# Modulation-vector reduction as one ones-matmul with a diagonal pick on the vector engine, and a new order of softmax statistics in the attention loop

A Trainium2 kernel in raw Bass, reviewed for correctness before it was run.

## The reference

~~~python
import math
import jax
import jax.numpy as jnp
from jax import lax
import numpy as np
D_MODEL = 1024
BATCH = 1
SEQ = 512
DEPTH = 2
GRID_W = 64
CTX_LEN = 256
POOL_W = 256
POOL_WINDOWS = (2, 4, 8, 16)
POOL_GROUP = POOL_W // len(POOL_WINDOWS)
CONV_W = 256
CONV_K = 31
DIFF_W = 256
DIFF_HEADS = 4
DIFF_DH = DIFF_W // (2 * DIFF_HEADS)
NA_W = 256
NA_HEADS = 4
NA_DH = NA_W // NA_HEADS
NA_ROWS = 8
NA_COLS = 16
D_MIX = POOL_W + CONV_W + DIFF_W + NA_W
D_FF = 2816
N_MOD = 9
ROPE_BASE = 10000.0
EPS = 1e-6
LN_EPS = 1e-5
Q_BLOCK = 128
NEG_INF = -1e30
OFF_POOL = 0
OFF_CONV = OFF_POOL + POOL_W
OFF_DIFF = OFF_CONV + 2 * CONV_W
OFF_NA = OFF_DIFF + 3 * DIFF_W
D_IN = OFF_NA + 3 * NA_W
kernel_name = "hybrid_parallel_mixer_dit_block"
def rmsnorm(x, g):
    xf = x.astype(jnp.float32)
    y = xf * lax.rsqrt(jnp.mean(xf * xf, axis=-1, keepdims=True) + EPS)
    return (y * g.astype(jnp.float32)).astype(x.dtype)
def layernorm(x, g, b):
    xf = x.astype(jnp.float32)
    mu = jnp.mean(xf, axis=-1, keepdims=True)
    var = jnp.mean(jnp.square(xf - mu), axis=-1, keepdims=True)
    y = (xf - mu) * lax.rsqrt(var + LN_EPS)
    return (y * g.astype(jnp.float32) + b.astype(jnp.float32)).astype(x.dtype)
def modulate_in(x, g, shift, scale):
    return rmsnorm(x, g) * (1 + scale) + shift
def swiglu(y, w_in, w_out):
    a, gt = jnp.split(y @ w_in, 2, axis=-1)
    return (jax.nn.silu(a) * gt) @ w_out
def axial_rope(x, n):
    dh = x.shape[-1]
    half = dh // 2
    nf = half // 2
    inv = jnp.power(ROPE_BASE, -jnp.arange(nf, dtype=jnp.float32) / nf)
    t = jnp.arange(n)
    out = []
    for pos, seg in ((t // GRID_W, x[..., :half]), (t % GRID_W, x[..., half:])):
        ang = pos.astype(jnp.float32)[:, None] * inv[None, :]
        cos = jnp.cos(ang).astype(x.dtype)
        sin = jnp.sin(ang).astype(x.dtype)
        s1, s2 = seg[..., :nf], seg[..., nf:]
        out += [s1 * cos - s2 * sin, s2 * cos + s1 * sin]
    return jnp.concatenate(out, axis=-1)
def pool_mixer(u, pool_w, pool_scale):
    n = u.shape[1]
    uf = u.astype(jnp.float32)
    cs = jnp.concatenate([jnp.zeros_like(uf[:, :1]), jnp.cumsum(uf, axis=1)], axis=1)
    t = jnp.arange(n)
    outs = []
    for gi, w in enumerate(POOL_WINDOWS):
        sl = slice(gi * POOL_GROUP, (gi + 1) * POOL_GROUP)
        lo = jnp.clip(t - w // 2, 0, n)
        hi = jnp.clip(t + w - w // 2, 0, n)
        csg = cs[..., sl]
        mean = (csg[:, hi] - csg[:, lo]) / (hi - lo).astype(jnp.float32)[None, :, None]
        d = (mean - uf[..., sl]).astype(u.dtype)
        outs.append(d @ pool_w[gi])
    return jnp.concatenate(outs, axis=-1) * pool_scale
def conv_module(u, dw, dw_b, ln_g, ln_b, pw, pw_b):
    a, g = jnp.split(u, 2, axis=-1)
    h = a * jax.nn.sigmoid(g)
    h = lax.conv_general_dilated(h, dw[:, None, :].astype(h.dtype), window_strides=(1,),
                                 padding=[(CONV_K // 2, CONV_K // 2)],
                                 dimension_numbers=('NWC', 'WIO', 'NWC'),
                                 feature_group_count=CONV_W) + dw_b
    h = jax.nn.silu(layernorm(h, ln_g, ln_b))
    return h @ pw + pw_b
def diff_attend(q, k, v, lam):
    b, h2, nq, _ = q.shape
    s = jnp.einsum('bhqd,bhkd->bhqk', q, k).astype(jnp.float32)
    p = jax.nn.softmax(s, axis=-1).reshape(b, h2 // 2, 2, nq, k.shape[2])
    w = p[:, :, 0] - lam * p[:, :, 1]
    return jnp.einsum('bhqk,bhkd->bhqd', w.astype(v.dtype), v)
def diff_mixer(zl, zc, lam_params, subln_g, li, need_ctx):
    b, n, _ = zl.shape
    lam_init = 0.8 - 0.6 * math.exp(-0.3 * li)
    lp = lam_params.astype(jnp.float32)
    lam = jnp.exp(jnp.sum(lp[0] * lp[1])) - jnp.exp(jnp.sum(lp[2] * lp[3])) + lam_init
    scale = DIFF_DH ** -0.5
    def split(z):
        m = z.shape[1]
        q = z[..., :DIFF_W].reshape(b, m, 2 * DIFF_HEADS, DIFF_DH).transpose(0, 2, 1, 3)
        k = z[..., DIFF_W:2 * DIFF_W].reshape(b, m, 2 * DIFF_HEADS, DIFF_DH).transpose(0, 2, 1, 3)
        v = z[..., 2 * DIFF_W:].reshape(b, m, DIFF_HEADS, 2 * DIFF_DH).transpose(0, 2, 1, 3)
        return q, k, v
    ql, kl, vl = split(zl)
    qc, kc, vc = split(zc)
    ql = axial_rope(ql, n) * scale
    kl = axial_rope(kl, n)
    k_all = jnp.concatenate([kl, kc], axis=2)
    v_all = jnp.concatenate([vl, vc], axis=2)
    nb = n // Q_BLOCK
    qb = ql.reshape(b, 2 * DIFF_HEADS, nb, Q_BLOCK, DIFF_DH).transpose(2, 0, 1, 3, 4)
    ob = lax.map(lambda qi: diff_attend(qi, k_all, v_all, lam), qb)
    ol = ob.transpose(1, 2, 0, 3, 4).reshape(b, DIFF_HEADS, n, 2 * DIFF_DH)
    def post(o):
        o = rmsnorm(o, subln_g) * (1 - lam_init)
        return o.transpose(0, 2, 1, 3).reshape(b, o.shape[2], DIFF_W)
    out_l = post(ol)
    out_c = post(diff_attend(qc * scale, kc, vc, lam)) if need_ctx else None
    return out_l, out_c
def na_mixer(zl, zc, rpb, need_ctx):
    b, n, _ = zl.shape
    rows = n // GRID_W
    kr = min(NA_ROWS, rows)
    scale = NA_DH ** -0.5
    def split(z):
        m = z.shape[1]
        q, k, v = (z[..., i * NA_W:(i + 1) * NA_W].reshape(b, m, NA_HEADS, NA_DH).transpose(0, 2, 1, 3)
                   for i in range(3))
        return q * scale, k, v
    ql, kl, vl = split(zl)
    qc, kc, vc = split(zc)
    grid = lambda t: t.reshape(b, NA_HEADS, rows, GRID_W, NA_DH)
    r = jnp.arange(rows)
    r_idx = jnp.clip(r - kr // 2, 0, rows - kr)[:, None] + jnp.arange(kr)[None, :]
    kb = grid(kl)[:, :, r_idx]
    vb = grid(vl)[:, :, r_idx]
    col = jnp.arange(GRID_W)
    c0 = jnp.clip(col - NA_COLS // 2, 0, GRID_W - NA_COLS)
    c_valid = (col[None, :] >= c0[:, None]) & (col[None, :] < c0[:, None] + NA_COLS)
    dr = r_idx - r[:, None] + (NA_ROWS - 1)
    dc = jnp.clip(col[None, :] - col[:, None], 1 - NA_COLS, NA_COLS - 1) + (NA_COLS - 1)
    bias = rpb[:, dr[:, None, :, None], dc[None, :, None, :]].astype(jnp.float32)
    qg = grid(ql)
    s_loc = jnp.einsum('bhrqd,bhrjkd->bhrqjk', qg, kb).astype(jnp.float32) + bias[None]
    s_loc = jnp.where(c_valid[:, None, :], s_loc, NEG_INF)
    s_ctx = jnp.einsum('bhrqd,bhcd->bhrqc', qg, kc).astype(jnp.float32)
    n_loc = kr * GRID_W
    s = jnp.concatenate([s_loc.reshape(b, NA_HEADS, rows, GRID_W, n_loc), s_ctx], axis=-1)
    p = jax.nn.softmax(s, axis=-1)
    p_loc = p[..., :n_loc].reshape(b, NA_HEADS, rows, GRID_W, kr, GRID_W).astype(vl.dtype)
    p_ctx = p[..., n_loc:].astype(vl.dtype)
    o = jnp.einsum('bhrqjk,bhrjkd->bhrqd', p_loc, vb) + jnp.einsum('bhrqc,bhcd->bhrqd', p_ctx, vc)
    merge = lambda t: t.transpose(0, 2, 1, 3).reshape(b, t.shape[2], NA_W)
    out_l = merge(o.reshape(b, NA_HEADS, n, NA_DH))
    out_c = None
    if need_ctx:
        pc = jax.nn.softmax(jnp.einsum('bhqd,bhkd->bhqk', qc, kc).astype(jnp.float32), axis=-1)
        out_c = merge(jnp.einsum('bhqk,bhkd->bhqd', pc.astype(vc.dtype), vc))
    return out_l, out_c
def token_mixer(yl, yc, lp, li, need_ctx):
    zl = yl @ lp['w_in']
    zc = yc @ lp['w_in']
    conv_args = (lp['conv_dw'], lp['conv_dw_b'], lp['conv_ln_g'], lp['conv_ln_b'], lp['conv_pw'], lp['conv_pw_b'])
    pool_l = pool_mixer(zl[..., OFF_POOL:OFF_CONV], lp['pool_w'], lp['pool_scale'])
    conv_l = conv_module(zl[..., OFF_CONV:OFF_DIFF], *conv_args)
    diff_l, diff_c = diff_mixer(zl[..., OFF_DIFF:OFF_NA], zc[..., OFF_DIFF:OFF_NA],
                                lp['diff_lambda'], lp['diff_subln_g'], li, need_ctx)
    na_l, na_c = na_mixer(zl[..., OFF_NA:], zc[..., OFF_NA:], lp['na_rpb'], need_ctx)
    out_l = jnp.concatenate([pool_l, conv_l, diff_l, na_l], axis=-1) @ lp['w_out']
    out_c = None
    if need_ctx:
        pool_c = pool_mixer(zc[..., OFF_POOL:OFF_CONV], lp['pool_w'], lp['pool_scale'])
        conv_c = conv_module(zc[..., OFF_CONV:OFF_DIFF], *conv_args)
        out_c = jnp.concatenate([pool_c, conv_c, diff_c, na_c], axis=-1) @ lp['w_out']
    return out_l, out_c
def trunk_layer(xl, xc, c, c_ctx, lp, li, need_ctx):
    b = c.shape[0]
    ml_all = (jax.nn.silu(c) @ lp['w_mod'] + lp['b_mod']).reshape(b, 1, N_MOD, D_MODEL)
    ml = [ml_all[:, :, i] for i in range(N_MOD)]
    mc = (jax.nn.silu(c_ctx) @ lp['w_mod'] + lp['b_mod']).reshape(N_MOD, D_MODEL)
    g = lp['g_norm']
    f_in, f_out = lp['ffn_in'], lp['ffn_out']
    xl = xl + 0.5 * ml[2] * swiglu(modulate_in(xl, g[0], ml[0], ml[1]), f_in[0], f_out[0])
    xc = xc + 0.5 * mc[2] * swiglu(modulate_in(xc, g[0], mc[0], mc[1]), f_in[0], f_out[0])
    ol, oc = token_mixer(modulate_in(xl, g[1], ml[3], ml[4]), modulate_in(xc, g[1], mc[3], mc[4]), lp, li, need_ctx)
    xl = xl + ml[5] * ol
    xl = xl + 0.5 * ml[8] * swiglu(modulate_in(xl, g[2], ml[6], ml[7]), f_in[1], f_out[1])
    if need_ctx:
        xc = xc + mc[5] * oc
        xc = xc + 0.5 * mc[8] * swiglu(modulate_in(xc, g[2], mc[6], mc[7]), f_in[1], f_out[1])
    return xl, xc
def setup_inputs(seed: int = 0) -> dict:
    key = jax.random.key(seed)
    ks = jax.random.split(key, 23)
    nrm = lambda k, shape, s: jax.random.normal(k, shape, jnp.float32) * s
    L, D = DEPTH, D_MODEL
    return {
        'x': nrm(ks[0], (BATCH, SEQ, D), 1.0),
        'c': nrm(ks[1], (BATCH, D), 1.0),
        'ctx': nrm(ks[2], (BATCH, CTX_LEN, D), 1.0),
        'c_ctx': nrm(ks[3], (D,), 1.0),
        'w_mod': nrm(ks[4], (L, D, N_MOD * D), 0.5 * D ** -0.5),
        'b_mod': nrm(ks[5], (L, N_MOD * D), 0.02),
        'g_norm': 1.0 + nrm(ks[6], (L, 3, D), 0.1),
        'ffn_in': nrm(ks[7], (L, 2, D, 2 * D_FF), D ** -0.5),
        'ffn_out': nrm(ks[8], (L, 2, D_FF, D), D_FF ** -0.5),
        'w_in': nrm(ks[9], (L, D, D_IN), D ** -0.5),
        'w_out': nrm(ks[10], (L, D_MIX, D), D_MIX ** -0.5),
        'pool_w': nrm(ks[11], (L, len(POOL_WINDOWS), POOL_GROUP, POOL_GROUP), POOL_GROUP ** -0.5),
        'pool_scale': 1.0 + nrm(ks[12], (L, POOL_W), 0.1),
        'conv_dw': nrm(ks[13], (L, CONV_K, CONV_W), CONV_K ** -0.5),
        'conv_dw_b': nrm(ks[14], (L, CONV_W), 0.02),
        'conv_ln_g': 1.0 + nrm(ks[15], (L, CONV_W), 0.1),
        'conv_ln_b': nrm(ks[16], (L, CONV_W), 0.02),
        'conv_pw': nrm(ks[17], (L, CONV_W, CONV_W), CONV_W ** -0.5),
        'conv_pw_b': nrm(ks[18], (L, CONV_W), 0.02),
        'diff_lambda': nrm(ks[19], (L, 4, DIFF_DH), 0.1),
        'diff_subln_g': 1.0 + nrm(ks[20], (L, 2 * DIFF_DH), 0.1),
        'na_rpb': nrm(ks[21], (L, NA_HEADS, 2 * NA_ROWS - 1, 2 * NA_COLS - 1), 0.1),
        'g_final': 1.0 + nrm(ks[22], (D,), 0.1),
    }
def reference(x, c, ctx, c_ctx, w_mod, b_mod, g_norm, ffn_in, ffn_out, w_in, w_out, pool_w, pool_scale,
              conv_dw, conv_dw_b, conv_ln_g, conv_ln_b, conv_pw, conv_pw_b, diff_lambda, diff_subln_g,
              na_rpb, g_final):
    xl, xc = x, ctx
    for li in range(DEPTH):
        lp = {
            'w_mod': w_mod[li], 'b_mod': b_mod[li], 'g_norm': g_norm[li],
            'ffn_in': ffn_in[li], 'ffn_out': ffn_out[li], 'w_in': w_in[li], 'w_out': w_out[li],
            'pool_w': pool_w[li], 'pool_scale': pool_scale[li],
            'conv_dw': conv_dw[li], 'conv_dw_b': conv_dw_b[li], 'conv_ln_g': conv_ln_g[li],
            'conv_ln_b': conv_ln_b[li], 'conv_pw': conv_pw[li], 'conv_pw_b': conv_pw_b[li],
            'diff_lambda': diff_lambda[li], 'diff_subln_g': diff_subln_g[li], 'na_rpb': na_rpb[li],
        }
        xl, xc = trunk_layer(xl, xc, c, c_ctx, lp, li, li < DEPTH - 1)
    return rmsnorm(xl, g_final)
_drawn_inputs = setup_inputs
def setup_inputs(seed=0):
    import zlib
    import numpy as np
    out = dict(_drawn_inputs(seed))
    spreads = {}
    factors = {'pool_scale': 2.944,
     'conv_dw_b': 8.0,
     'conv_ln_g': 3.703,
     'conv_ln_b': 23.158,
     'conv_pw_b': 8.0,
     'diff_lambda': 5.851,
     'diff_subln_g': 3.66,
     'na_rpb': 45.157}
    for name, (base, spread) in spreads.items():
        noise = np.random.default_rng([zlib.crc32(name.encode()), seed]).standard_normal(out[name].shape)
        drawn = base * np.exp(spread * noise) if base else spread * noise
        out[name] = jnp.asarray(drawn.astype(out[name].dtype))
    for name, factor in factors.items():
        out[name] = (out[name] * factor).astype(out[name].dtype)
    return out
~~~

## The kernel before

This version passed the check below.

Parts that the change does not touch are left out, as marked.

~~~python
import math
import numpy as np
import concourse.bass as bass
from concourse import mybir
F32 = mybir.dt.float32
F32R = mybir.dt.float32r
ALU = mybir.AluOpType
ACT = mybir.ActivationFunctionType
AX_X = mybir.AxisListType.X
P = 128
D = 1024
LAYERS = 2
LAT = 512
CTX = 256
TOK = LAT + CTX
DC = D // P
F = 2816
FC = F // P
FG = FC // 2
N_MOD = 9
GRID_W = 64
GRID_H = LAT // GRID_W
NA_COLS = 16
RPB_R = 15
RPB_C = 31
CONV_K = 31
HALO = CONV_K // 2
W = 256
WC = W // P
HEADS = 4
DH = 64
DIFF_DH = 32
EPS = 1e-6
LN_EPS = 1e-5
POOL_WINDOWS = (2, 4, 8, 16)
RPB_PAD = 64
LAG = (4, 5)
CONV_A, CONV_G, POOL_U, DIFF_Q, DIFF_K, DIFF_V, NA_Q, NA_K, NA_V = range(0, 18, 2)
Z_UNITS = 18
Z_COLUMNS = [W, 2 * W, 0, 3 * W, 4 * W, 5 * W, 6 * W, 7 * W, 8 * W]
MOD_COLS = 256
MOD_BLOCKS = N_MOD * D // MOD_COLS
MOD_ALL = LAYERS * MOD_BLOCKS
MOD_STEPS = 2 * DC
MOD_FIRST = 2 * D // MOD_COLS
CONV_LEN = HALO + LAT + HALO + CTX + HALO
CONV_OUT = LAT + HALO + CTX
CONV_LAT = slice(0, LAT)
CONV_CTX = slice(LAT + HALO, CONV_OUT)
PPAD = 8
POOL_LEN = PPAD + LAT + PPAD + CTX + PPAD
# ... lines 52 to 59 left out
def plan_phases():
    out, unit = [], 0
    def add(name, layer, half, group, pairs, kc, tokens):
        nonlocal unit
        p = Phase(name, layer, half, group, pairs, kc, tokens, unit)
# ... lines 65 to 79 left out
PHASES = plan_phases()
# ... lines 81 to 87 left out
MOD_PLAN = plan_mod_blocks()
# ... lines 89 to 98 left out
def attention_steps(with_ctx):
    out = []
    for h in range(HEADS):
        tiles = [(t, False) for t in range(LAT // P)] + [(t, True) for t in range(CTX // P)] * with_ctx
        out += [("diff", h, (t,), c, n == len(tiles) - 1) for n, (t, c) in enumerate(tiles)]
    for h in range(HEADS):
        tiles = [((0, 1), False), ((2, 3), False)] + [((0, 1), True)] * with_ctx
        out += [("na", h, t, c, n == len(tiles) - 1) for n, (t, c) in enumerate(tiles)]
    return out
def value_steps(with_ctx):
    lengths = [0] * (2 * HEADS)
    for kind, h, *_ in attention_steps(with_ctx):
        lengths[h + HEADS * (kind == "na")] += 1
    return [min(4, n) for n in lengths[1:]] + [1]
def z_segments(layer):
    if layer < LAYERS - 1:
        return [(0, 1, TOK), (1, 2, TOK), (2, Z_UNITS // 2 - 1, TOK), (Z_UNITS // 2 - 1, Z_UNITS // 2, TOK)]
    return [(0, 1, LAT), (1, 2, LAT), (2, DIFF_K // 2, LAT), (DIFF_K // 2, NA_Q // 2, TOK),
            (NA_Q // 2, NA_K // 2, LAT), (NA_K // 2, NA_V // 2, TOK), (NA_V // 2, Z_UNITS // 2, TOK)]
SEMAPHORES = [
    *(f"mod_first{b}" for b in range(MOD_FIRST)), "qk_hi", "qk_lo", "stacked0", "stacked1", "cond", "x_in", "first_step", "mod_rounded", "mod_parts",
    "inputs", "mixer_consts", "const_rows",
    "raw_loaded0", "raw_loaded1", "split_hi", "split_lo", "unit_done", "slot_free0", "slot_free1",
    "mod_raw", "mod_sum", "mod_vec", "cond_silu", "mod_step",
    "hidden_hi", "hidden_lo", "square", "sum_squares", "norm_sum", "norm_sqrt", "rstd",
    "early_done", "updated", "normed0", "normed1", "affine", "y_hi", "y_lo", "scale_ready", "gates_ready",
    "rope_tables", "rope_step", "rope_done", "lam_in", "lam_exp", "lam_step", "lam_ready",
    "zeros", "conv_u", "conv_acc", "conv_mean", "conv_cent", "conv_sq", "conv_var", "conv_sqrt",
    "conv_rstd", "conv_norm", "conv_act", "conv_pw", "conv_out",
    "pool_step", "pool_tables", "pool_d", "pool_mm", "pool_out", "mixer_weights", "blocks_zero",
    "v_turned", "v_ready0", "v_ready1", "band_raw", "band_step", "band_ready",
    "scores", "neg_max", "exp", "stat", "sums_inverted", "probs", "half_scaled", "turned", "probs_t", "pv", "head_out",
    "head_sq", "head_sum", "head_sqrt", "head_rstd", "head_norm", "final", "out_stored",
]
class Tally:
    def __init__(self, engine, sems):
# ... lines 135 to 143 left out
def trunk(nc, xT, cond, w_mod, b_mod, gains, g_final, w_up, w_down, w_in, w_out, pool_w, conv_pw,
          conv_vec, conv_taps, lam_in, subln, rpb, consts, rope, pool_inv, masks, out):
    sems = {name: nc.alloc_semaphore(name) for name in SEMAPHORES}
    cursor = [((nc.sbuf_base + 31) // 32) * 32]
    def place(name, shape, dtype=F32, at=None):
        size = 4 * int(np.prod(shape[1:]))
        at = (at + 31) // 32 * 32 if at is not None else None
        if at is None:
            at = cursor[0]
            cursor[0] = at + (size + 31) // 32 * 32
        return nc.alloc_sbuf_tensor_at(name, shape, dtype, offset=at)
    x = place("x", [P, DC, TOK])
    raw = [place(f"w_raw{s}", [P, FG, P]) for s in range(2)]
    w_hi = [place(f"w_hi{s}", [P, FG, P], F32R) for s in range(2)]
    w_lo = [place(f"w_lo{s}", [P, FG, P], F32R) for s in range(2)]
    at_mod = cursor[0]
    mod_raw = place("mod_raw", [P, DC, MOD_COLS])
    rope_t = place("rope_t", [P, 4, LAT], at=at_mod)
    at_acc = cursor[0]
    mod_acc = place("mod_acc", [P, 2, MOD_COLS])
    mod_lo = place("mod_lo", [P, 2, MOD_COLS], F32R, at=at_acc)
    mod_hi = place("mod_hi", [P, 2, MOD_COLS], F32R)
    mod_vec = place("mod_vec", [P, 2, LAYERS * N_MOD * DC])
    mod_bias = place("mod_bias", [P, 1, LAYERS * N_MOD * DC])
    gain = place("gain", [P, LAYERS * 3, DC])
    gain_f = place("gain_f", [P, DC])
    cvec = place("cvec", [P, 2, DC])
    cact = place("cact", [P, 2, DC])
    scale1 = place("scale1", [P, 2, DC])
    gates = place("gates", [P, 2, DC])
    eps_t = place("eps_t", [P, 2])
    ones = place("ones", [P, P])
    one_r = place("one_r", [P, 2], F32R)
    ident = place("ident", [P, P])
    pairsum = place("pairsum", [P, P])
    backward = place("backward", [P, P])
    mask = place("mask", [P, 2, GRID_W])
    cvecs = place("cvecs", [P, LAYERS, 5, WC])
    ctaps = place("ctaps", [P, LAYERS, WC, CONV_K])
    sub_g = place("sub_g", [P, LAYERS])
    lam_rows = place("lam_rows", [P, LAYERS, 4, DIFF_DH])
    lam = place("lam", [P, 8])
    nmax = place("nmax", [P, 4])
    esum = place("esum", [P, 4])
    rsum = place("rsum", [P, 4])
    nrsum = place("nrsum", [P, 4])
    act_buf = place("act_buf", [P, TOK])
    hid_buf = place("hid_buf", [P, TOK])
    at_sq = cursor[0]
    sq = [place(f"sq{s}", [P, TOK]) for s in range(2)]
    at_rstd = cursor[0]
    rstd = place("rstd", [P, POOL_LEN])
    at_ssq = cursor[0]
    ssq = place("ssq", [P, TOK])
    pw_sb = place("pw_sb", [P, WC, W], at=at_ssq)
    pool_sb = place("pool_sb", [P, WC, P], at=at_ssq + 4 * WC * W)
    at_y = cursor[0]
    y_hi = place("y_hi", [P, DC, TOK], F32R)
    y_lo = place("y_lo", [P, DC, TOK], F32R)
    at_h = cursor[0]
    h_hi = place("h_hi", [P, FG, TOK], F32R)
    h_lo = place("h_lo", [P, FG, TOK], F32R)
# ... lines 206 to 222 left out
    bands.append(place("band3", [P, RPB_R - 1, GRID_W], at=at_h + 4 * DIFF_Q * TOK))
    qk_lo = place("qk_lo", [P, 4, TOK], F32R, at=at_h + DIFF_Q * chunk)
    qk_hi = [place(f"qk_hi{i}", [P, TOK], F32R, at=at)
             for i, at in enumerate((at_probs1, at_h + NA_V * chunk, at_probs1 + chunk, at_h + (NA_V + 1) * chunk))]
    places = [(at_mod, at_mod + chunk, at_probs1 + 2 * chunk, at_probs1 + 3 * chunk),
              (at_sq, at_sq + chunk, at_rstd, at_ssq),
              (at_mod, at_mod + chunk, at_h + (DIFF_V + 1) * chunk, at_h + DIFF_K * chunk)]
    places.append(places[1])
    stacks = [[place(f"stack{h}{i}", [P, TOK], F32R, at=at) for i, at in enumerate(tiles)] for h, tiles in enumerate(places)]
    mixed = [z[:, POOL_U, :], z[:, POOL_U + 1, :], z[:, 0, :], z[:, 2, :],
             z[:, DIFF_V, :], z[:, DIFF_V + 1, :], z[:, NA_V, :], z[:, NA_V + 1, :]]
    ps = nc.alloc_psum_tensor("ps", [P, 8 * 512], F32)
    slot = [ps[:, 0:1024], ps[:, 1024:2048]]
    turn = ps[:, 2048:3072]
    outs = ps[:, 3072:4096]
    mod_ps = ps[:, 3072:3080].rearrange("p (t c n) -> p t c n", t=2, c=2)
    mod_start_ps = ps[:, 3072:3072 + 4 * DC].rearrange("p (c t) -> p c t", t=2)
    slot_free = ["slot_free0", "slot_free1"]
    raw_loaded = ["raw_loaded0", "raw_loaded1"]
    def spans(tokens):
        return ((0, LAT), (LAT, TOK)) if tokens == TOK else ((0, LAT),)
    def halves(tokens):
        return ((0, LAT, 0), (LAT, TOK, 1)) if tokens == TOK else ((0, LAT // 2, 0), (LAT // 2, LAT, 0))
    def kinds(tokens):
        return tuple(enumerate(spans(tokens)))
    def next_norm(p):
        if p.name == "mix_out":
            return p.layer, 2
        if p.half == 0:
            return p.layer, 1
        return (p.layer + 1, 0) if p.layer + 1 < LAYERS else None
# ... lines 254 to 263 left out
    def scores_before(layer):
        return sum(2 * len(attention_steps(n < LAYERS - 1)) for n in range(layer))
    def diff_scores(layer):
        return 2 * sum(s[0] == "diff" for s in attention_steps(layer < LAYERS - 1))
    def turned_before(layer):
        return sum(sum(len(s[2]) for s in attention_steps(n < LAYERS - 1)) for n in range(layer))
    with nc.Block() as block:
        @block.sync
        def _(sp):
# ... lines 273 to 297 left out
            def stack_heads(layer):
                scored = scores_before(layer)
                per_head = diff_scores(layer) // HEADS
                for h in range(HEADS):
                    if h % 2 == 0:
                        sp.wait_ge(sems["qk_hi"], 4 * layer + h + 2)
                        sp.wait_ge(sems["qk_lo"], 4 * layer + h + 2)
                    if h == 1:
                        sp.wait_ge(sems["conv_pw"], WC * (layer + 1))
                    if h >= 2:
                        sp.wait_ge(sems["scores"], scored + (h - 1) * per_head)
                    if h == 2:
                        sp.wait_ge(sems["stacked1"], 16 * 12 * (2 * layer + 1))
                    for s in range(2):
                        c = h // 2
                        rows = slice(DIFF_DH * ((2 * h + s) % 4), DIFF_DH * ((2 * h + s) % 4) + DIFF_DH)
                        nq = TOK if layer < LAYERS - 1 else LAT
                        parts = {"q_hi": qk_hi[c][rows, 0:nq], "q_lo": qk_lo[rows, c, 0:nq],
                                 "k_hi": qk_hi[WC + c][rows, :], "k_lo": qk_lo[rows, WC + c, :]}
                        for tile, names in ((stacks[h][s], ("q_hi", "q_hi", "q_lo")), (stacks[h][2 + s], ("k_hi", "k_lo", "k_hi"))):
                            for r, name in enumerate(names):
# ... lines 319 to 321 left out
            for p in PHASES:
                if p is PHASES[0]:
                    for s in range(2):
                        fetch(p, 0, s, wait=False)
                if p.name == "mix_out":
                    for s in range(2):
                        fetch(p, 0, s)
                    stack_heads(p.layer)
                start = 1 if p is PHASES[0] or p.name == "mix_out" else 0
                with loop(sp, start, p.pairs) as i:
                    for s in range(2):
                        fetch(p, i, s)
            for half, (a, b, _) in enumerate(halves(LAT)):
                sp.wait_ge(sems["final"], DC * (half + 1))
                sp.dma_start(out[:, :, a:b], o_final[:, :, a:b]).then_inc(sems["out_stored"], 16)
            sp.wait_ge(sems["out_stored"], 32)
        @block.gpsimd
        def _(pool):
            t = Tally(pool, sems)
            pool.memset(ones[:, :], 1.0).then_inc(sems["const_rows"], 1)
            pool.memset(eps_t[:, 0:1], EPS).then_inc(sems["const_rows"], 1)
            t.wait("const_rows", 2)
            pool.tensor_copy(one_r[:, :], ones[:, 0:2]).then_inc(sems["const_rows"], 1)
            pool.memset(eps_t[:, 1:2], LN_EPS).then_inc(sems["const_rows"], 1)
            def fetch_mod(b, wait=True):
                if wait:
                    pool.wait_ge(sems["mod_step"], MOD_STEPS * b - MOD_STEPS * MOD_FIRST)
                pool.dma_start(mod_raw[:, :, :], w_mod[b]).then_inc(sems["mod_raw"], 16)
            ones2 = ones[:, 0:1].rearrange("p (a b) -> p a b", a=1).to_broadcast([P, 2, MOD_COLS])
            def round_mod(b):
                pool.wait_ge(sems["mod_step"], MOD_STEPS * b - MOD_STEPS * (MOD_FIRST - 1))
                pool.tensor_tensor(mod_hi[:, :, :], mod_acc[:, :, :], ones2, ALU.mult).then_inc(sems["mod_rounded"], 1)
                pool.wait_ge(sems["mod_rounded"], b - (MOD_FIRST - 1))
                pool.tensor_tensor(mod_lo[:, :, :], mod_acc[:, :, :], mod_hi[:, :, :].bitcast(F32),
                                   ALU.subtract).then_inc(sems["mod_parts"], 1)
            def mixer(layer, mods_before):
                pool.wait_ge(sems["mod_step"], MOD_STEPS * (mods_before - MOD_FIRST))
                pool.dma_start(rope_t[:, :, :], rope).then_inc(sems["rope_tables"], 16)
                pool.wait_ge(sems["norm_sum"], 2 * (2 + 3 * layer))
# ... lines 361 to 405 left out
                def mask_band(h, row):
# ... lines 407 to 409 left out
                    pool.tensor_tensor(bands[h][:, :, :], bands[h][:, :, :], m,
                                       (ALU.mult, ALU.add)[row]).then_inc(sems[("band_step", "band_ready")[row]], 1)
                for h in range(HEADS - 1):
                    load_band(h)
# ... lines 414 to 417 left out
                for n_split, c in enumerate((0, 2, 1, 3)):
                    pool.wait_ge(sems["qk_hi"], 4 * layer + n_split + 1)
                    w = TOK if c >= WC or layer < LAYERS - 1 else LAT
                    pool.tensor_tensor(qk_lo[:, c, 0:w], z[:, DIFF_Q + c, 0:w], qk_hi[c][:, 0:w].bitcast(F32),
                                       ALU.subtract).then_inc(sems["qk_lo"], 1)
                na_step = 0
                for k, (kind, h, tiles, ctx, last) in enumerate(attention_steps(layer < LAYERS - 1)):
# ... lines 425 to 448 left out
            norms = [0]
            fetch_mod(MOD_FIRST, wait=False)
            normalize(TOK)
            fetched = MOD_FIRST + 1
# ... lines 453 to 470 left out
        def _(act):
# ... lines 472 to 479 left out
            def square(src, s, tokens, wait_buffer):
                if wait_buffer is not None:
                    act.wait_ge(sems["sum_squares"], wait_buffer)
                act.activation(sq[s][:, 0:tokens], src, ACT.Square).then_inc(sems["square"], 1)
# ... lines 484 to 487 left out
            def make_y(layer, norm, tokens, after=None):
                t.wait("scale_ready")
                shift = mod_chunk(layer, 3 * norm)
                for half, (a, b, k) in enumerate(halves(tokens)):
                    for m in range(DC):
# ... lines 493 to 496 left out
                        act.activation(buf[:, a:b], sq[m % 2][:, a:b], ACT.Identity,
                                       bias=mod_vec[:, k, shift + m:shift + m + 1],
                                       scale=scale1[:, k, m:m + 1]).then_inc(sems["affine"], 1)
                        t.wait("affine")
                        if half == 0:
                            act.activation(y_hi[:, m, a:b], buf[:, a:b], ACT.Copy).then_inc(sems["y_hi"], 1)
                            if after:
                                after(m)
                y_made[0] += 2 * DC
            y_made = [0]
            ssq_made = [0]
            hidden = [0]
            for b in range(MOD_FIRST):
                act.dma_start(mod_start[:, b, :, :], w_mod[b]).then_inc(sems[f"mod_first{b}"], 16)
            t.wait("cond", 16)
            act.activation(cact[:, :, :], cvec[:, :, :], ACT.Silu).then_inc(sems["cond_silu"], 1)
            t.wait("x_in", 16)
            t.wait("const_rows", 4)
            for m in range(DC):
                square(x[:, m, :], m % 2, TOK, m - 1 if m >= 2 else None)
            ssq_made[0] += DC - 1
            root(TOK, 0)
            root(TOK, 1)
            t.wait("inputs", 16 * 11)
            for s in range(2):
                act.wait_ge(sems[raw_loaded[s]], 16)
                act.activation(w_hi[s][:, 0:DC, :], raw[s][:, 0:DC, :], ACT.Copy).then_inc(sems["split_hi"], 1)
            make_y(0, 0, TOK)
            def up(p, mods):
                n = p.tokens
                h0 = hidden[0]
                pair0 = p.first // 2
                def body(i, ahead):
# ... lines 530 to 601 left out
            def mixer(layer):
# ... lines 603 to 609 left out
                def qk_hi_part(c):
                    w = TOK if c >= WC else n
                    act.activation(qk_hi[c][:, 0:w], z[:, DIFF_Q + c, 0:w], ACT.Copy).then_inc(sems["qk_hi"], 1)
                act.wait_ge(sems["rope_done"], layer + 1)
                qk_hi_part(0)
# ... lines 615 to 625 left out
                t.wait("conv_var")
                act.activation(rstd[:, 0:n], outs[:, 0:n], ACT.Sqrt, bias=eps_t[:, 1:2], scale=1.0 / W).then_inc(sems["conv_sqrt"], 1)
                for c in range(WC):
                    t.wait("pool_mm")
# ... lines 630 to 641 left out
                def copy_out(c):
                    t.wait("pv", 2)
                    act.activation(mixed[c][:, 0:n], outs[:, 0:n], ACT.Copy).then_inc(sems["head_out"], 1)
                def exponentials(k, s):
                    kind, h, tiles, ctx, _ = steps[k]
                    keys = slice(LAT, TOK) if ctx else slice(0, TOK)
                    t.wait("neg_max")
                    if k >= 2:
                        before = step_tiles[k - 3] if k >= 3 else tiles0
                        act.wait_ge(sems["turned"], before + min(s + 1, len(steps[k - 2][2])))
                    e = (k % 2) * 2 + s
                    act.activation(e_sb[:, e, keys], slot[s][:, keys], ACT.Exp, bias=nmax[:, e:e + 1],
# ... lines 654 to 719 left out
        def _(dve):
# ... lines 721 to 729 left out
            def mod_block(b):
                dve.wait_ge(sems["mod_raw"], 16 * b - 16 * (MOD_FIRST - 1))
                if not isinstance(b, int) or b > MOD_FIRST:
                    dve.wait_ge(sems["mod_sum"], b - (MOD_FIRST - 1))
                for k in range(DC):
                    for tok in range(2):
                        c = cact[:, tok, k:k + 1]
                        if k:
                            dve.wait_ge(sems["mod_step"], MOD_STEPS * b + (2 * k + tok - 1 - MOD_STEPS * MOD_FIRST))
                        if k == 0:
                            ins = dve.tensor_scalar(mod_acc[:, tok, :], mod_raw[:, k, :], c, None, ALU.mult)
                        else:
                            ins = dve.scalar_tensor_tensor(mod_acc[:, tok, :], mod_raw[:, k, :], c, mod_acc[:, tok, :],
                                                           ALU.mult, ALU.add)
                        ins.then_inc(sems["mod_step"], 1)
            def mod_finish(b):
                dve.wait_ge(sems["mod_sum"], b - (MOD_FIRST - 2))
                dve.tensor_tensor(mod_vec[:, :, bass.ds(2 * b, 2)], mod_ps[:, :, :, 0],
                                  mod_bias[:, :, bass.ds(2 * b, 2)].to_broadcast([P, 2, 2]),
                                  ALU.add).then_inc(sems["mod_vec"], 1)
            def add_squares(m_first, s, tokens, made):
                if m_first:
                    dve.tensor_copy(ssq[:, 0:tokens], sq[s][:, 0:tokens]).then_inc(sems["sum_squares"], 1)
                else:
                    dve.wait_ge(sems["sum_squares"], made)
                    dve.tensor_tensor(ssq[:, 0:tokens], ssq[:, 0:tokens], sq[s][:, 0:tokens], ALU.add).then_inc(sems["sum_squares"], 1)
            def invert_root(tokens, half):
                a, b, _ = halves(tokens)[half]
                t.wait("norm_sqrt")
                dve.reciprocal(rstd[:, a:b], rstd[:, a:b]).then_inc(sems["rstd"], 1)
                t.wait("rstd")
            def mods_ready(layer, i):
                dve.wait_ge(sems["mod_vec"], (mod_chunk(layer, i) + DC) // 2)
            def make_scale(layer, norm):
                mods_ready(layer, 3 * norm + 1)
                a = mod_chunk(layer, 3 * norm + 1)
                for tok in range(2):
                    ins = dve.scalar_tensor_tensor(scale1[:, tok, :], mod_vec[:, tok, a:a + DC], 1.0,
                                                   gain[:, 3 * layer + norm, :], ALU.add, ALU.mult)
                ins.then_inc(sems["scale_ready"], 1)
            def make_y(tokens, after=None):
# ... lines 771 to 852 left out
            def down_last(p, b0, mods, norm):
# ... lines 854 to 864 left out
                def add_square(half):
                    lo, hi, _ = parts[half]
                    dve.wait_ge(sems["square"], q0 + 2 * i + 1 + 2 * half)
                    dve.wait_ge(sems["sum_squares"], s0 + 2 * i + half)
                    dve.tensor_tensor(ssq[:, lo:hi], ssq[:, lo:hi], sq[0][:, lo:hi], ALU.add).then_inc(sems["sum_squares"], 1)
                def second_update(s):
                    dve.wait_ge(sems["unit_done"], 2 * i + p.first + s + 1)
# ... lines 872 to 901 left out
            def mix_in(p):
# ... lines 903 to 921 left out
                def rope(chunk, table):
                    half = DIFF_DH // 4
                    part = z[:, chunk, 0:LAT]
                    dve.stream_shuffle(sq[0][:, 0:LAT], part, [d ^ half for d in range(DIFF_DH)]).then_inc(sems["rope_step"], 1)
                    dve.tensor_tensor(sq[1][:, 0:LAT], part, rope_t[:, table, :], ALU.mult).then_inc(sems["rope_step"], 1)
                    t.wait("rope_step", 2)
                    dve.tensor_tensor(sq[0][:, 0:LAT], sq[0][:, 0:LAT], rope_t[:, table + 1, :], ALU.mult).then_inc(sems["rope_step"], 1)
                    t.wait("rope_step")
                    dve.tensor_tensor(part, sq[1][:, 0:LAT], sq[0][:, 0:LAT], ALU.add).then_inc(sems["rope_step"], 1)
                    t.wait("rope_step")
                def copied(u):
# ... lines 933 to 968 left out
            def mixer(layer):
# ... lines 970 to 975 left out
                dve.tensor_reduce(lam[:, 0:2], sq[0][:, 0:2 * DIFF_DH].rearrange("p (a b) -> p a b", a=2), AX_X,
                                  ALU.add).then_inc(sems["lam_in"], 1)
                t.wait("lam_exp")
                dve.tensor_tensor(lam[:, 4:5], lam[:, 3:4], lam[:, 2:3], ALU.subtract).then_inc(sems["lam_step"], 1)
                t.wait("lam_step")
                dve.tensor_scalar(lam[:, 5:6], lam[:, 4:5], -lam_init(layer), None, ALU.add).then_inc(sems["lam_step"], 1)
                dve.tensor_scalar(lam[:, 6:7], sub_g[:, layer:layer + 1], 1.0 - lam_init(layer), None, ALU.mult).then_inc(sems["lam_step"], 1)
                t.wait("lam_step", 2)
# ... lines 984 to 1002 left out
                def maxima(k, s):
# ... lines 1004 to 1007 left out
                    dve.tensor_reduce(nmax[:, e:e + 1], slot[s][:, keys], AX_X, ALU.max,
                                      negate=True).then_inc(sems["neg_max"], 1)
                def invert_sums(k):
                    e0 = (k % 2) * 2
                    t.wait("exp", 2)
                    if k >= 2 or layer:
                        dve.wait_ge(sems["half_scaled"], scores_before(layer) // 2 + k - 1)
                    if steps[k][0] == "diff":
                        dve.reciprocal(rsum[:, e0:e0 + 2], esum[:, e0:e0 + 2]).then_inc(sems["stat"], 1)
                        t.wait("stat")
# ... lines 1018 to 1020 left out
                    else:
                        dve.reciprocal(rsum[:, e0:e0 + 2], esum[:, e0:e0 + 2]).then_inc(sems["sums_inverted"], 1)
                        t.wait("sums_inverted")
                def scale_probs(k):
                    kind, h, tiles, ctx, _ = steps[k]
                    keys = slice(LAT, TOK) if ctx else slice(0, TOK)
                    e0 = (k % 2) * 2
                    if kind == "diff":
                        dve.wait_ge(sems["half_scaled"], scores_before(layer) // 2 + k + 1)
                        ins = dve.scalar_tensor_tensor(e_sb[:, e0, keys], e_sb[:, e0, keys], rsum[:, e0:e0 + 1],
                                                       e_sb[:, e0 + 1, keys], ALU.mult, ALU.add)
                    else:
                        ins = dve.tensor_scalar(e_sb[:, e0, keys], e_sb[:, e0, keys], rsum[:, e0:e0 + 1], None, ALU.mult)
                    ins.then_inc(sems["probs"], 1)
                for k in range(len(steps) + 3):
                    if k < len(steps):
                        maxima(k, 0)
                    if 1 <= k <= len(steps):
                        invert_sums(k - 1)
                    if k < len(steps):
                        maxima(k, 1)
                    if 1 <= k <= len(steps):
                        scale_probs(k - 1)
                    if norm_at is not None and norm_at <= k < norm_at + n // CTX:
                        if k == norm_at:
                            t.wait("head_sqrt")
                        part = slice(CTX * (k - norm_at), CTX * (k - norm_at) + CTX)
                        dve.reciprocal(hid_buf[:, part], hid_buf[:, part]).then_inc(sems["head_rstd"], 1)
                        t.wait("head_rstd")
                        dve.scalar_tensor_tensor(mixed[norm_due][:, part], mixed[norm_due][:, part], lam[:, 6:7], hid_buf[:, part],
                                                 ALU.mult, ALU.mult).then_inc(sems["head_norm"], 1)
                    if 2 <= k < len(steps) + 2:
                        kind, h, tiles, ctx, last = steps[k - 2]
                        if last and kind == "diff" and h % 2:
                            norm_due, norm_at = 4 + h // 2, k + spread[h] + 2
# ... lines 1056 to 1060 left out
            def first_sums(blocks):
                for j in blocks:
                    dve.wait_ge(sems[f"mod_first{2 * j + 1}"], 16)
                    for k in range(DC):
                        for tok in range(2):
                            src, c = mod_start[:, 2 * j + 1, k, :], cact[:, tok, k:k + 1]
                            acc = mod_start_acc[:, j, tok, :]
                            if k == 0:
                                ins = dve.tensor_scalar(acc, src, c, None, ALU.mult)
                            else:
                                dve.wait_ge(sems["first_step"], MOD_STEPS * j + 2 * k + tok - 1)
                                ins = dve.scalar_tensor_tensor(acc, src, c, acc, ALU.mult, ALU.add)
                            ins.then_inc(sems["first_step"], 1)
            first_sums(range(1))
            dve.wait_ge(sems["x_in"], 16)
            for m in range(DC - 1):
                dve.wait_ge(sems["square"], m + 1)
# ... lines 1078 to 1089 left out
            for tok in range(2):
                dve.tensor_tensor(mod_vec[:, tok, 0:2 * DC], mod_start_ps[:, :, tok], mod_bias[:, 0, 0:2 * DC],
                                  ALU.add).then_inc(sems["mod_vec"], MOD_FIRST // 2)
            make_scale(0, 0)
            make_y(TOK)
# ... lines 1095 to 1110 left out
                for m in range(DC):
                    dve.scalar_tensor_tensor(o_final[:, m, a:b], x[:, m, a:b], gain_f[:, m:m + 1], rstd[:, a:b],
                                             ALU.mult, ALU.mult).then_inc(sems["final"], 1)
        @block.tensor
        def _(pe):
            t = Tally(pe, sems)
            y_made, hidden, ssq_made, squares_made = [0], [0], [0], [0]
            def product(s, k, kc, rhs_hi, rhs_lo, ranges):
                for n, (w, r) in enumerate(((w_hi, rhs_hi), (w_lo, rhs_hi), (w_hi, rhs_lo))):
                    for a, b, at in ranges:
                        mm = pe.matmul(slot[s][:, at:at + b - a], w[s][:, k, :], r[:, k, a:b],
                                       start=(k == 0 and n == 0), stop=(k == kc - 1 and n == 2))
                return mm
            def mod_reduce(b):
                pe.wait_ge(sems["mod_parts"], b - (MOD_FIRST - 1))
                for tok in range(2):
                    for c in range(MOD_COLS // P):
                        for part in (mod_hi, mod_lo):
                            mm = pe.matmul(mod_ps[:, tok, c, :], part[:, tok, P * c:P * c + P], one_r[:, :],
                                           start=(part is mod_hi), stop=(part is mod_lo))
                mm.then_inc(sems["mod_sum"], 1)
            def norm_reduce(tokens, half):
                a, b, _ = halves(tokens)[half]
                for src, last in ((ssq, False), (sq[1], True)):
                    pe.wait_ge(sems["square" if last else "sum_squares"], (squares_made if last else ssq_made)[0])
                    mm = pe.matmul(turn[:, LAT * half:LAT * half + b - a], ones[:, :], src[:, a:b], start=not last, stop=last)
                mm.then_inc(sems["norm_sum"], 1)
            def run_last(p, b0, with_mod, rhs_hi, rhs_lo):
                i = p.pairs - 1
                (a0, c0, _), (a1, c1, _) = halves(p.tokens)
                for s in range(2):
                    pe.wait_ge(sems["split_lo"], 2 * i + p.first + s + 1)
                    pe.wait_ge(sems[slot_free[s]], p.first // 2 + i)
                    for k in range(p.kc):
                        mm = product(s, k, p.kc, rhs_hi, rhs_lo, [(a0, c0, 0)])
# ... lines 1146 to 1203 left out
            def mixer(layer):
# ... lines 1205 to 1288 left out
                for k in range(len(steps) + 3):
# ... lines 1290 to 1309 left out
                    if pv_from is not None and pv_from <= k < pv_from + spread[heads]:
# ... lines 1311 to 1318 left out
                        products += [(key, True) for key in range(LAT // P, TOK // P)] * with_ctx
                        share = -(-len(products) // spread[heads])
                        for key, of_ctx in products[share * (k - pv_from):share * (k - pv_from + 1)]:
                            if of_ctx:
                                n_key = key - LAT // P
                                mm = pe.matmul(outs[rows, LAT:TOK], v_sb[:, key, col:col + DH], ctx_probs[heads % 2][:, n_key, :],
                                               start=(n_key == 0), stop=(key == TOK // P - 1))
                            else:
                                mm = pe.matmul(outs[rows, 0:LAT], v_sb[:, key, col:col + DH], probs_t[heads % 2][:, key, :],
                                               start=(key == 0), stop=(key == TOK // P - 1))
                        if k == pv_from + spread[heads] - 1:
                            mm.then_inc(sems["pv"], 1)
                            heads += 1
                            pv_from = None
                            if kind == "diff" and h % 2:
                                norm_at = k + 1
                    if turned and turned[4]:
                        pv_head, pv_tiles, pv_from = turned[0:2], tiles_turned, k + 1
                t.skip("head_out")
                t.skip("exp", 2)
                pe.wait_ge(sems["exp"], t.n["exp"])
            t.wait("cond_silu")
            for b in range(0, MOD_FIRST, 2):
                if b == MOD_FIRST // 2:
                    t.wait("const_rows", 4)
                    ssq_made[0] += DC - 1
                    squares_made[0] += DC
                    norm_reduce(TOK, 0)
                    norm_reduce(TOK, 1)
                pe.wait_ge(sems[f"mod_first{b}"], 16)
                for c in range(MOD_COLS // P):
                    for k in range(DC):
                        mm = pe.matmul(mod_start_ps[:, MOD_COLS // P * b + c, :], mod_start[:, b, k, P * c:P * c + P],
                                       cact[:, :, k], start=(k == 0), stop=(k == DC - 1))
            t.wait("inputs", 16 * 11)
            for j in range(MOD_FIRST // 2):
                pe.wait_ge(sems["first_step"], MOD_STEPS * (j + 1))
                for tok in range(2):
                    for c in range(MOD_COLS // P):
                        mm = pe.matmul(mod_start_ps[:, MOD_COLS // P * (2 * j + 1) + c, tok:tok + 1],
                                       mod_start_acc[:, j, tok, P * c:P * c + P], ones[:, 0:1], start=True, stop=True)
            mm.then_inc(sems["mod_sum"], 1)
            y_made[0] += 2 * DC
# ... lines 1362 to 1440 left out
def kernel(**inputs):
# ... lines 1442 to 1445 left out
    args = {k: nc.dram_tensor(f"in_{k}", a.shape, F32, kind="ExternalInput").ap() for k, a in arrays.items()}
    args["out"] = nc.dram_tensor("out_x", (P, DC, LAT), F32, kind="ExternalOutput").ap()
# ... lines 1448 to 1452 left out
~~~

## The change

The cross-partition sum of each modulation block used eight small matmuls with N = 2. It now uses two float32r matmuls: a 128×128 matrix of ones is stationary, and the hi and lo parts stream through as 512 columns. Every output partition then holds all 512 sums, so the vector engine multiplies by the identity, reduces along the free axis and adds the bias. New buffers reuse existing space: `mod_diag` lies on `mod_hi`, and `ones_r` lies on `ones`. In the attention loop `invert_sums(k - 1)` moves ahead of `maxima(k, 0)`, so GpSimd gets the reciprocals earlier.

~~~diff
--- before.py
+++ after.py
@@ -115,9 +115,9 @@
         return [(0, 1, TOK), (1, 2, TOK), (2, Z_UNITS // 2 - 1, TOK), (Z_UNITS // 2 - 1, Z_UNITS // 2, TOK)]
     return [(0, 1, LAT), (1, 2, LAT), (2, DIFF_K // 2, LAT), (DIFF_K // 2, NA_Q // 2, TOK),
             (NA_Q // 2, NA_K // 2, LAT), (NA_K // 2, NA_V // 2, TOK), (NA_V // 2, Z_UNITS // 2, TOK)]
 SEMAPHORES = [
-    *(f"mod_first{b}" for b in range(MOD_FIRST)), "qk_hi", "qk_lo", "stacked0", "stacked1", "cond", "x_in", "first_step", "mod_rounded", "mod_parts",
+    *(f"mod_first{b}" for b in range(MOD_FIRST)), "qk_hi", "qk_lo", "stacked0", "stacked1", "cond", "x_in", "first_step", "mod_rounded", "mod_parts", "mod_diagonal",
     "inputs", "mixer_consts", "const_rows",
     "raw_loaded0", "raw_loaded1", "split_hi", "split_lo", "unit_done", "slot_free0", "slot_free1",
     "mod_raw", "mod_sum", "mod_vec", "cond_silu", "mod_step",
     "hidden_hi", "hidden_lo", "square", "sum_squares", "norm_sum", "norm_sqrt", "rstd",
@@ -161,9 +161,12 @@
     rope_t = place("rope_t", [P, 4, LAT], at=at_mod)
     at_acc = cursor[0]
     mod_acc = place("mod_acc", [P, 2, MOD_COLS])
     mod_lo = place("mod_lo", [P, 2, MOD_COLS], F32R, at=at_acc)
+    at_mod_hi = cursor[0]
     mod_hi = place("mod_hi", [P, 2, MOD_COLS], F32R)
+    mod_diag = place("mod_diag", [P, 4, P], at=at_mod_hi)
+    mod_out = place("mod_out", [P, 4])
     mod_vec = place("mod_vec", [P, 2, LAYERS * N_MOD * DC])
     mod_bias = place("mod_bias", [P, 1, LAYERS * N_MOD * DC])
     gain = place("gain", [P, LAYERS * 3, DC])
     gain_f = place("gain_f", [P, DC])
@@ -171,10 +174,11 @@
     cact = place("cact", [P, 2, DC])
     scale1 = place("scale1", [P, 2, DC])
     gates = place("gates", [P, 2, DC])
     eps_t = place("eps_t", [P, 2])
-    ones = place("ones", [P, P])
-    one_r = place("one_r", [P, 2], F32R)
+    at_ones = cursor[0]
+    ones_r = place("ones_r", [P, P], F32R)
+    ones = place("ones", [P, P], at=at_ones)
     ident = place("ident", [P, P])
     pairsum = place("pairsum", [P, P])
     backward = place("backward", [P, P])
     mask = place("mask", [P, 2, GRID_W])
@@ -234,9 +238,9 @@
     ps = nc.alloc_psum_tensor("ps", [P, 8 * 512], F32)
     slot = [ps[:, 0:1024], ps[:, 1024:2048]]
     turn = ps[:, 2048:3072]
     outs = ps[:, 3072:4096]
-    mod_ps = ps[:, 3072:3080].rearrange("p (t c n) -> p t c n", t=2, c=2)
+    mod_ps = outs[:, 0:2 * MOD_COLS]
     mod_start_ps = ps[:, 3072:3072 + 4 * DC].rearrange("p (c t) -> p c t", t=2)
     slot_free = ["slot_free0", "slot_free1"]
     raw_loaded = ["raw_loaded0", "raw_loaded1"]
     def spans(tokens):
@@ -339,10 +343,8 @@
         def _(pool):
             t = Tally(pool, sems)
             pool.memset(ones[:, :], 1.0).then_inc(sems["const_rows"], 1)
             pool.memset(eps_t[:, 0:1], EPS).then_inc(sems["const_rows"], 1)
-            t.wait("const_rows", 2)
-            pool.tensor_copy(one_r[:, :], ones[:, 0:2]).then_inc(sems["const_rows"], 1)
             pool.memset(eps_t[:, 1:2], LN_EPS).then_inc(sems["const_rows"], 1)
             def fetch_mod(b, wait=True):
                 if wait:
                     pool.wait_ge(sems["mod_step"], MOD_STEPS * b - MOD_STEPS * MOD_FIRST)
@@ -510,9 +512,9 @@
                 act.dma_start(mod_start[:, b, :, :], w_mod[b]).then_inc(sems[f"mod_first{b}"], 16)
             t.wait("cond", 16)
             act.activation(cact[:, :, :], cvec[:, :, :], ACT.Silu).then_inc(sems["cond_silu"], 1)
             t.wait("x_in", 16)
-            t.wait("const_rows", 4)
+            t.wait("const_rows", 3)
             for m in range(DC):
                 square(x[:, m, :], m % 2, TOK, m - 1 if m >= 2 else None)
             ssq_made[0] += DC - 1
             root(TOK, 0)
@@ -743,9 +745,15 @@
                                                            ALU.mult, ALU.add)
                         ins.then_inc(sems["mod_step"], 1)
             def mod_finish(b):
                 dve.wait_ge(sems["mod_sum"], b - (MOD_FIRST - 2))
-                dve.tensor_tensor(mod_vec[:, :, bass.ds(2 * b, 2)], mod_ps[:, :, :, 0],
+                dve.tensor_tensor(mod_diag[:, :, :], mod_ps.rearrange("p (n q) -> p n q", q=P),
+                                  ident[:, :].rearrange("p (a q) -> p a q", a=1).to_broadcast([P, 4, P]),
+                                  ALU.mult).then_inc(sems["mod_diagonal"], 1)
+                dve.wait_ge(sems["mod_diagonal"], 2 * b - (2 * MOD_FIRST - 1))
+                dve.tensor_reduce(mod_out[:, :], mod_diag[:, :, :], AX_X, ALU.add).then_inc(sems["mod_diagonal"], 1)
+                dve.wait_ge(sems["mod_diagonal"], 2 * b - (2 * MOD_FIRST - 2))
+                dve.tensor_tensor(mod_vec[:, :, bass.ds(2 * b, 2)], mod_out[:, :].rearrange("p (t c) -> p t c", t=2),
                                   mod_bias[:, :, bass.ds(2 * b, 2)].to_broadcast([P, 2, 2]),
                                   ALU.add).then_inc(sems["mod_vec"], 1)
             def add_squares(m_first, s, tokens, made):
                 if m_first:
@@ -1032,12 +1040,12 @@
                     else:
                         ins = dve.tensor_scalar(e_sb[:, e0, keys], e_sb[:, e0, keys], rsum[:, e0:e0 + 1], None, ALU.mult)
                     ins.then_inc(sems["probs"], 1)
                 for k in range(len(steps) + 3):
+                    if 1 <= k <= len(steps):
+                        invert_sums(k - 1)
                     if k < len(steps):
                         maxima(k, 0)
-                    if 1 <= k <= len(steps):
-                        invert_sums(k - 1)
                     if k < len(steps):
                         maxima(k, 1)
                     if 1 <= k <= len(steps):
                         scale_probs(k - 1)
@@ -1122,13 +1130,10 @@
                                        start=(k == 0 and n == 0), stop=(k == kc - 1 and n == 2))
                 return mm
             def mod_reduce(b):
                 pe.wait_ge(sems["mod_parts"], b - (MOD_FIRST - 1))
-                for tok in range(2):
-                    for c in range(MOD_COLS // P):
-                        for part in (mod_hi, mod_lo):
-                            mm = pe.matmul(mod_ps[:, tok, c, :], part[:, tok, P * c:P * c + P], one_r[:, :],
-                                           start=(part is mod_hi), stop=(part is mod_lo))
+                for part in (mod_hi, mod_lo):
+                    mm = pe.matmul(mod_ps, ones_r[:, :], part[:, :, :], start=(part is mod_hi), stop=(part is mod_lo))
                 mm.then_inc(sems["mod_sum"], 1)
             def norm_reduce(tokens, half):
                 a, b, _ = halves(tokens)[half]
                 for src, last in ((ssq, False), (sq[1], True)):
@@ -1339,9 +1344,9 @@
                 pe.wait_ge(sems["exp"], t.n["exp"])
             t.wait("cond_silu")
             for b in range(0, MOD_FIRST, 2):
                 if b == MOD_FIRST // 2:
-                    t.wait("const_rows", 4)
+                    t.wait("const_rows", 3)
                     ssq_made[0] += DC - 1
                     squares_made[0] += DC
                     norm_reduce(TOK, 0)
                     norm_reduce(TOK, 1)
~~~

## The check

The check is the build for the chip, then a run in the instruction-level simulator with its race detector on. The run must end, and the outputs must be finite and agree with the reference within bounds. The ways it can end:

A. it passes
B. a data race: two accesses to the same memory (SBUF, PSUM or DRAM) that nothing orders, a PSUM bank conflict among them
C. a semaphore race: a wait that different increments can meet, or an increment or clear that is not ordered with a wait and can change what the wait sees
D. deadlock or hang: instructions wait on each other for ever, whether the build finds the cycle, the simulator stops, or the run times out
E. NaN or inf turns up in an output or on the way
F. wrong values: finite, but they differ from the reference by more than the check allows
G. a read of memory that was never written or still holds another tile's data, or an access out of bounds
H. the build refuses the kernel: no space, an operand or instruction that the hardware rules do not allow, or a check of the builder such as low-precision accumulation
I. the chip stops the program with an error

## The review, before the run

**`mod_diag` over `mod_hi`.** Both are 2048 bytes per partition. VectorE writes `mod_diag` after `dve.wait_ge(sems["mod_sum"], b - (MOD_FIRST - 2))`. The prologue adds 1 and block 8 adds the second, so the threshold of 2 for b = 8 means PE has finished reading `mod_hi` and `mod_lo`. GpSimd's read of `mod_hi` precedes `mod_parts`, which precedes the matmul.

The next writer is `round_mod(b + 1)`, which waits for all 16 `mod_step` of block b + 1. That is safe only if `mod_finish(b)` precedes `mod_block(b + 1)` in VectorE order, and the call sites are not shown. The old kernel leaned on much the same order: `mod_reduce(b + 1)` overwrites `mod_ps` after only `mod_parts`, while `mod_finish(b)` reads it. The redundant-looking `mod_sum` wait in `mod_block` leaves some doubt.

**PSUM.** `mod_ps = outs[:, 0:2 * MOD_COLS]` is columns 3072–3583, exactly bank 6. That is 512 fp32, the one-bank limit on the Trainium skill's PSUM page. The old eight columns were in the same bank. Visible users of `outs` in bank 6 start at column 0, so existing orderings against `mod_start_ps` and `copy_out` should still cover it. Start on hi and stop on lo form one group.

**Arithmetic.** Output row m holds sum over p of `part[p, t, 128c + m']` for every column. Multiplying by `ident` and reducing over q leaves column 128n + p, with n = 2t + c. The `(t c)` rearrangement matches `mod_vec[:, :, 2b:2b+2]`. Zeros and ones are exact, so precision is unchanged.

**`mod_diagonal` counts.** For b = 8 the waits are 1 and 2; for b = 9 they are 3 and 4. Each matches two increments per block. VectorE alone increments and waits.

**`ident`.** It must be loaded before block 8 finishes. PE waits for `inputs` 16 × 11 before the first `mod_sum`, and VectorE waits on a later `mod_sum`. Eleven matches the small constants, with `ident`, `pairsum`, `backward` and `mask` among them. The load itself is not shown.

**`const_rows`.** Three memsets remain, and both visible waits became 3. GpSimd lost its own wait before reading `ones2` in `round_mod`. ACT waits for 3 before the squares and PE before `norm_reduce`; VectorE consumes their results before the modulation steps that release GpSimd. The order is therefore kept transitively.

**`ones_r`.** Nothing writes it under its own name or as float32r; its bytes come from the fp32 memset of `ones`. The value 1.0 is exact and the bytes are written, so there is no NaN. A build rule that a float32r operand must come from a rounding producer could object: the old `tensor_copy` into `one_r` hints at such care. The alias has no producer of the wrong type under its own name.

**Matmul shapes.** The output is [128, 512] and the moving operand [128, 2, 256]. Element counts agree, though the ranks differ. VectorE takes one PSUM input and one SBUF input, which is legal.

**SBUF size.** `mod_out` adds 32 bytes and `one_r` gives 32 back, so later offsets are unchanged. This matters because the layout comes to roughly 207 KiB of about 208.

**Attention reorder.** `invert_sums(k - 1)` waits for both exponentials of step k − 1. Their maxima were issued in iteration k − 1, and the earlier probabilities they depend on are also done, so no cycle through `maxima(k, 0)` appears. Its `half_scaled` threshold covers steps up to k − 3, which protects the `rsum` slot being overwritten. `scores`, `exp` and `stat` are each still consumed in order.

**Least trust.** The `ones_r` alias at build, then the unseen call order of `mod_finish` against `mod_block`.

Chances: A 67%, B 11%, C 1%, D 3%, E 1%, F 2%, G 3%, H 11%, I 1%.

Forecast: A.

## The result

The version read memory that it had not written, or went out of bounds.

~~~text
RuntimeError: Attempt to read data for sbuf tensor ones_r_72 (id: 29) accessed memory that's potentially conflicting with
  - ones_73 (line 154, 
~~~

## The repair

A later version passed the same check. Against the failing version:

~~~diff
--- before.py
+++ after.py
@@ -169,21 +169,20 @@
     mod_vec = place("mod_vec", [P, 2, LAYERS * N_MOD * DC])
     mod_bias = place("mod_bias", [P, 1, LAYERS * N_MOD * DC])
     gain = place("gain", [P, LAYERS * 3, DC])
     gain_f = place("gain_f", [P, DC])
     cvec = place("cvec", [P, 2, DC])
     cact = place("cact", [P, 2, DC])
     scale1 = place("scale1", [P, 2, DC])
     gates = place("gates", [P, 2, DC])
     eps_t = place("eps_t", [P, 2])
-    at_ones = cursor[0]
     ones_r = place("ones_r", [P, P], F32R)
-    ones = place("ones", [P, P], at=at_ones)
+    ones = ones_r[:, :].bitcast(F32)
     ident = place("ident", [P, P])
     pairsum = place("pairsum", [P, P])
     backward = place("backward", [P, P])
     mask = place("mask", [P, 2, GRID_W])
     cvecs = place("cvecs", [P, LAYERS, 5, WC])
     ctaps = place("ctaps", [P, LAYERS, WC, CONV_K])
     sub_g = place("sub_g", [P, LAYERS])
     lam_rows = place("lam_rows", [P, LAYERS, 4, DIFF_DH])
     lam = place("lam", [P, 8])
~~~

## Why

**The fault.** Two lines place two separate tensors on the same 512 bytes of every partition:

`ones_r = place("ones_r", [P, P], F32R)`
`ones = place("ones", [P, P], at=at_ones)`

Both have shape [128, 128] with four-byte elements, and `at_ones` is the cursor value at which `ones_r` was placed. The overlap is therefore total.

The change uses the name `ones_r` in only one other place, and that is a read in `mod_reduce`:

`mm = pe.matmul(mod_ps, ones_r[:, :], part[:, :, :], start=(part is mod_hi), stop=(part is mod_lo))`

The name is new, so the diff holds every use of it, and none of them is a write. The bytes are filled only through the other tensor, by `pool.memset(ones[:, :], 1.0)`.

**How the message arises.**
1. GpSimd's first instruction writes 1.0 through `ones`, so the bytes now count as data of `ones`.
2. No instruction ever writes `ones_r`.
3. A matmul of `mod_reduce` takes `ones_r` as its stationary operand.
4. The tool looks for data of `ones_r`, finds bytes held by `ones`, and refuses: "Attempt to read data for sbuf tensor ones_r_72 (id: 29) accessed memory that's potentially conflicting with", followed by `ones_73`.

Counting down the file from the omission marker "lines 135 to 143", "line 154" is `return nc.alloc_sbuf_tensor_at(...)` in `place`. It names where the conflicting tensor was allocated, not the instruction that read it.

No wait is missing. Whatever the semaphores do, `ones_r` has no writer.

**Why the other overlaps pass.** Overlap alone is not refused. `mod_lo` lies on `mod_acc`, but GpSimd writes `mod_lo` before PE reads it. `mod_diag` lies on `mod_hi`, but `mod_finish` writes `mod_diag` before reducing it. `rope_t` lies on `mod_raw` and is loaded by its own DMA. In each case the reader's tensor is written under its own name first.

The earlier version had a separate `one_r`, filled by `pool.tensor_copy(one_r[:, :], ones[:, 0:2])`. The change removed that copy and put nothing in its place that writes the float32r tensor.

**The repair.** It drops `at_ones` and the second allocation, and makes `ones` a view:

`ones = ones_r[:, :].bitcast(F32)`

Only one tensor remains. The memset through `ones` is now a write of `ones_r`, and the matmul reads a tensor that has been written. The uses of `ones` that are printed only index it, which the view allows. The kernel already used the idiom in `mod_hi[:, :, :].bitcast(F32)`.

The repair changes no address, value, instruction or wait. It removes the cause of the objection, because the declared ownership now agrees with the real use. It does not correct any wrong data, and none is shown.

The printed repair has no other change. The wide matmul, the diagonal pick, the `mod_diagonal` counts, the `const_rows` threshold of 3 and the moved `invert_sums` all stay, and the later version passed with them.

**Not settled.** The message is cut off within its first entry, so further conflicts may have been listed. It names neither the reading instruction nor the moment of failure.

## On a chip

Probably no harm: both names have the same address, the memset puts 1.0 there, and the repair that passed keeps those bytes and that order. The Trainium skill's SBUF page describes an operand as a start address with step and count pairs, so a tensor's name does not reach the chip. This rests on the code and that page; nothing was run on a chip.

## The review in hindsight

The review found the decisive fact and named the place of least trust correctly: "Nothing writes it under its own name or as float32r". It then stopped at "The value 1.0 is exact and the bytes are written, so there is no NaN." Nothing in the result contradicts that sentence, but it settles only the bytes. It left out whether a write through `ones` counts as a write of `ones_r`, when the two names are two allocations.

The remaining doubt about the alias went to a dtype rule at build, with H at 11% and G at 3%. The sentence "The alias has no producer of the wrong type under its own name" even counted the missing producer as reassurance.

A comparison with the other overlaps would have shown the difference before any run. `mod_lo`, `mod_diag` and `rope_t` are each written under their own name before they are read, and `ones_r` is only read. The kernel's own `.bitcast(F32)` on `mod_hi` showed the way to give one tensor two dtypes. The checks on `mod_diag`, the counts, the arithmetic and the reordered loop were not contradicted, since the later version passed with all of them.

## What to carry to other kernels

When two allocations share an address, list the writes and reads of each name separately; here a name that was read but never written was refused, although the bytes had been filled through the other name. If the same bytes are wanted under two dtypes, consider one allocation with a bitcast view; the view converts and rounds nothing, so check that the values are right in both dtypes, as the review did for 1.0. When a change deletes a copy into a typed buffer, look for what now writes the buffer that replaces it.
